# A change to a kernel

A Trainium2 kernel in raw Bass. Each change is traced through the code before it is run; then its result is given, and at the end why.

## The inputs

From the reference program:

~~~python
D_MODEL = 1024
BATCH = 1
SEQ = 256
DEPTH = 1
N_META = 16
EPS = 1e-6
D_HY = 512
HY_GROUPS = 8
HY_SHORT = 3
HY_EMB = 33
HY_BANDS = (HY_EMB - 1) // 2
HY_FFN = 64
HY_TARGET = 1e-2
HY_DECAY_HI = 0.3
HY_DECAY_LO = 1.5
D_RG = 1024
RG_HEADS = 8
RG_HEAD_DIM = D_RG // RG_HEADS
RG_CONV = 4
RG_C = 8.0
PEER_HEADS = 8
N_KEYS = 128
N_EXPERTS = N_KEYS * N_KEYS
D_KEY = 256
D_HALF = D_KEY // 2
PEER_TOPK = 16
PEER_CHUNK = 16
D_IN = 3 * D_HY + 2 * D_RG + 2 * D_MODEL
DEPTH_2 = 2
N_A = DEPTH_2 // 2
N_B = DEPTH_2 - N_A
HEAD_DIM = 64
CHUNK = 128
N_SG = 12
SG_WIDTH = N_SG * HEAD_DIM
DIL_PAIRS = ((128, 1), (512, 4), (2048, 16))
HEADS_PER_DIL = 4
N_DIL_HEADS = HEADS_PER_DIL * len(DIL_PAIRS)
DIL_Q_WIDTH = N_DIL_HEADS * HEAD_DIM
DIL_OUT_WIDTH = HEADS_PER_DIL * HEAD_DIM
N_MEM = 256
MEM_HEADS = 4
MEM_WIDTH = MEM_HEADS * HEAD_DIM
N_EXPERTS_2 = 16
N_EXPERT_GROUPS = 4
EXPERTS_PER_GROUP = N_EXPERTS_2 // N_EXPERT_GROUPS
TOP_K = 2
D_EXPERT = 1024
MOE_BLOCK = 128
def setup_inputs(seed=0):
    out = dict(first_inputs(seed))
    for name, value in second_inputs(seed + 1).items():
        if name != "x":
            out[name + "_2"] = value
    return out
def setup_inputs(seed=0):
    import zlib
    import numpy as np
    out = dict(_drawn_inputs(seed))
    spreads = {}
    factors = {'rg_gate_b': 4.338, 'sg_ln_g_2': 8.0, 'sg_ln_b_2': 8.0, 'hy_freq': 2.734}
    for name, (base, spread) in spreads.items():
        noise = np.random.default_rng([zlib.crc32(name.encode()), seed]).standard_normal(out[name].shape)
        drawn = base * np.exp(spread * noise) if base else spread * noise
        out[name] = __import__('jax').numpy.asarray(drawn.astype(out[name].dtype))
    for name, factor in factors.items():
        out[name] = (out[name] * factor).astype(out[name].dtype)
    return out
~~~

## The kernel

This version passes the check below. Parts that the changes do not touch are left out, as marked.

~~~python
import math
from contextlib import ExitStack
import numpy as np
import concourse.bass as bass
from concourse import mybir
F32 = mybir.dt.float32
U32 = mybir.dt.uint32
ALU = mybir.AluOpType
ACT = mybir.ActivationFunctionType
X_AXIS = mybir.AxisListType.X
P = 128
D = 1024
DC = D // P
T = 256
TT = T // P
NM = 16
L = T + NM
EPS = 1e-6
D_HY = 512
HT = D_HY // P
# ... lines 21 to 23 left out
RH = D_RG // P
RG_CONV = 4
RG_C = 8.0
D_IN = 3 * D_HY + 2 * D_RG + 2 * D
PROJ_TILES = D_IN // P
# ... lines 29 to 34 left out
PH = 8
NKEYS = 128
TOPK = 16
# ... lines 38 to 52 left out
ATT_SCALE = 1.0 / math.sqrt(HD)
BIG = 1e30
TWO_PI_HI = 6.28125
TWO_PI_LO = 2 * math.pi - TWO_PI_HI
# ... lines 57 to 63 stand in the diff
    COL[_name] = NCOLS
    NCOLS += _w
class Room:
    def __init__(self, total, at=0):
# ... lines 68 to 91 left out
class MemoryHeads:
    def __init__(self, K, sem, tile, xt, qt, sb, pt, stats, out, turn_banks, query_bank, score_banks, p_banks, value_bank):
        cut = K.cut
# ... lines 95 to 97 left out
        self.XT = cut(xt, P, DC, P)
# ... lines 99 to 103 left out
        self.s_mm = sem("heads_x_turned_queries_scores_p_turned_values")
        self.s_act = sem("heads_xT_qT_exps_pT")
        self.s_vec = sem("heads_max_out")
    def tensor_turn(self, pe):
        K, t = self.K, self.tile
        for n in range(2):
            for c in range(4):
                m = pe.transpose(K.bank[self.turn_banks[n]][:, c * P:(c + 1) * P], K.h_res[:, t, (4 * n + c) * P:(4 * n + c + 1) * P], K.ident)
            m.then_inc(self.s_mm, 1)
    def scalar_turned(self, act, a):
        for n in range(2):
            act.wait_ge(self.s_mm, HX_TURNED + n + 1)
            a.activation(self.XT[:, 4 * n:4 * n + 4, :], self.K.bank[self.turn_banks[n]][:, :].rearrange("p (a b) -> p a b", a=4),
                         ACT.Copy).then_inc(self.s_act, 1)
    def tensor_queries(self, te, pe):
# ... lines 119 to 125 left out
        m.then_inc(self.s_mm, 1)
    def scalar_queries(self, act, a):
        act.wait_ge(self.s_mm, HQ_MM)
        a.activation(self.QT, self.K.bank[self.query_bank][:, 0:MEM_PAIRS * P].rearrange("p (a b) -> p a b", a=MEM_PAIRS),
                     ACT.Copy).then_inc(self.s_act, 1)
    def tensor_scores(self, te, pe):
        K = self.K
        te.wait_ge(self.s_act, HQ_COPIED)
        for p in range(MEM_PAIRS):
            for j in range(2):
                r = slice(j * HD, (j + 1) * HD)
                m = pe.matmul(K.bank[self.score_banks[j]][:, p * T:(p + 1) * T], self.QT[r, p, :], K.MKT[0][r, p, :], start=True, stop=True)
                if p == MEM_PAIRS - 1:
                    m.then_inc(self.s_mm, 1)
    def vector_scores(self, ve, do, v):
        K = self.K
        do(v.memset(self.LSUM_ALL, 0.0))
        for j in range(2):
            ve.wait_ge(self.s_mm, HS_MM + j + 1)
# ... lines 145 to 147 left out
    def scalar_exps(self, act, a):
        for j in range(2):
            act.wait_ge(self.s_vec, H_MAX + j + 1)
            for p in range(MEM_PAIRS):
                a.activation(self.SB[:, j, p, :], self.SB[:, j, p, :], ACT.Exp, bias=self.NEGM[:, p, j:j + 1],
                             accum_out=self.LSUM[:, p, j:j + 1]).then_inc(self.s_act, 1)
    def tensor_p_turned(self, te, pe):
        K = self.K
        for j in range(2):
# ... lines 157 to 161 left out
            m.then_inc(self.s_mm, 1)
    def scalar_p_turned(self, act, a):
        for j in range(2):
            act.wait_ge(self.s_mm, HP_TURNED + j + 1)
            a.activation(self.PT[:, j, :, :], self.K.bank[self.p_banks[j]][:, :].rearrange("p (a b) -> p a b", a=2 * MEM_PAIRS),
                         ACT.Copy).then_inc(self.s_act, 1)
    def tensor_values(self, te, pe):
# ... lines 169 to 176 left out
        m.then_inc(self.s_mm, 1)
    def vector_values(self, ve, do, v):
        ve.wait_ge(self.s_act, HP_COPIED)
        do(v.reciprocal(self.RL_ALL, self.LSUM_ALL))
        ve.wait_ge(self.s_mm, HV_MM)
# ... lines 182 to 184 left out
def front_stage(K):
    nc, cut, bank, sem, d, ident, H = K.nc, K.cut, K.bank, K.sem, K.dram, K.ident, K.h_res
    v, a, pe = nc.vector, nc.scalar, nc.tensor
    R = TOPK
    UNITS = TT * PH
    HP = 2 * PH
# ... lines 191 to 196 stand in the diff
    scan = at.take(4 * RH * L)
    ring = at.take(2 * DC * 512)
    early = at.take(DC * D)
    spec = at.take(DC * D)
    nT = at.take(DC * L)
    tail = at.take((PROJ_TILES - T_RG) * T)
    gatew = at.take(4 * RH * P)
    ii = at.take(RH * L)
    th = at.take(RH * L)
    COLS = cut(at.take(NCOLS), P, NCOLS)
    SM = cut(at.take(290), P, 290)
    NT = cut(nT, P, DC, L)
    RING = [cut(ring + k * DC * 512, P, DC, 512) for k in range(2)]
# ... lines 210 to 228 left out
    ARG = cut(spec, HY_FFN, L)
    TURNS = cut(spec + L, HY_FFN, L)
    hc = spec + 2 * 3 * D_HY
    HCV = cut(hc, P, 3 * HT, L)
    YHY = cut(hc + HT * L, P, HT, T)
    hids = hc + 3 * HT * L
    ZT = cut(hids, HY_EMB, L)
    HID = cut(hids, P, L)
    assert hids + L <= nT
    GATEW = cut(gatew, P, 4 * RH, P)
    HYOUT = cut(gatew, P, HT, D)
    II = cut(ii, P, RH, L)
    YRG = cut(ii, P, DC, T)
    TH = cut(th, P, RH, L)
    DECAY = cut(ii, P, 2, 3, D_HY)
    RG, G1, G2 = (cut(tail + n * DC * T, P, DC, T) for n in range(3))
    W1, W2, HB = SM[0:HY_EMB, 0:64], SM[0:HY_FFN, 64:128], SM[0:HY_FFN, 128:132]
    LT = [SM[:, 140 + 16 * n:156 + 16 * n] for n in range(8)]
# ... lines 247 to 253 stand in the diff
    S = [cut(base, P, PH, 2, NKEYS) for base in (th, tail + DC * T)]
    S_FLAT = [cut(base, P, PH * 2 * NKEYS) for base in (th, tail + DC * T)]
    DIAG = cut(nT + D, P, R, HALF)
# ... lines 257 to 268 stand in the diff
    TIF = cut(mid.take(2 * R), P, 2, R)
    CS = cut(mid.take(R), P, R)
    CI = cut(mid.take(R), P, R).bitcast(U32)
    CJ = cut(mid.take(2 * R), P, 2, R).bitcast(U32)
    CF = cut(mid.take(2 * R), P, 2, R)
    E12 = cut(mid.take(2 * R), P, 2, R)
    late = Room(ii + RH * L, ii + D)
    DOTS, GELU, WGT = (cut(late.take(UNITS * R), P, UNITS, R) for n in range(3))
    IDX = cut(scan + DC * D, P, 4, R).bitcast(U32)
    EXPS = cut(scan + DC * D + 4 * R, P, 4, R)
    MEMT = cut(scan + KV_COLS, P, DC, T)
    WMEM = [cut(base, P, DC, MEM_W) for base in (scan + KV_COLS + DC * T, gatew)]
# ... lines 281 to 283 left out
    assert XT_0 >= tail + 5 * DC * P and XT_0 + DC * P <= tail + 3 * DC * T and WIN_A >= tail + D
# ... lines 285 to 292 left out
    PSS, PMS, PROOT, NEG, FSS = few[:, 0:4], few[:, 4:6], few[:, 6:8], few[:, 8:9], few[:, 10:12]
# ... lines 294 to 297 left out
    TURN_BANKS = ((6, 7), (0, 1))
    HY_BANKS = (6, 7, 2, 3)
    US_BANKS = ((4, 5), (6, 7), (2, 3))
    QUERIES = ((0, 0, 0, 2, 4, 5), (0, 0, 2, 4, 6, 7)) + tuple(
# ... lines 302 to 309 left out
    GROUPS = [(n * Q, n * Q + Q) for n in range(UNITS * QUADS - 1)]
# ... lines 311 to 314 left out
    slot_of, landed, freed = [], [], []
# ... lines 316 to 325 left out
        for g, (qt, k, lo, hi, _, _) in enumerate(QUERIES):
            if (qt, k) == (t, h // 2) and lo <= h % 2 * 2 < hi:
                return g + 1
    def col(name, n=0):
        return COLS[:, COL[name] + n:COL[name] + n + 1]
# ... lines 331 to 339 left out
    s_mm, s_ev = sem("mix_proj_mm"), sem("mix_proj")
# ... lines 341 to 348 left out
    s_hom, s_hg, s_rom, s_mg, s_wm, s_res = (sem("mix_" + n) for n in (
        "hyout_mm", "hyout_gated", "rgout_mm", "merged", "wout_mm", "residual"))
    s_gain, s_keys = sem("peer_gains_in"), sem("peer_keys_in")
    s_wq = [sem(f"peer_wq{k}_in") for k in range(4)]
    s_ones = sem("peer_diag_ones")
    s_psq, s_pms, s_proot, s_xf, s_tr, s_xt = (sem("peer_" + n) for n in ("squares", "meansq", "root", "xn", "turned", "xT"))
    s_qm, s_q, s_sm, s_s = sem("peer_q_mm"), sem("peer_qT"), sem("peer_score_mm"), sem("peer_scores")
    s_cs, s_neg, s_ex, s_idx = sem("peer_chosen"), sem("peer_minus_top"), sem("peer_exp"), sem("peer_indices")
# ... lines 357 to 367 left out
    with nc.Block() as block:
        @block.sync
        def _(sp):
            sp.dma_start(H[:, :, :], d["x"].rearrange("(m p) n -> p m n", p=P)).then_inc(s_x, 16)
# ... lines 372 to 379 left out
            def fill(b):
                if b >= 2:
                    sp.wait_ge(s_mm, b * 4 - 4)
# ... lines 383 to 391 left out
            sp.dma_start(HYOUT, d["hy_out"][0].rearrange("p (c n) -> p c n", c=HT)).then_inc(s_hyo, 16)
# ... lines 393 to 398 left out
            sp.dma_start(GF, d["g_ffn"].partition_broadcast(P)).then_inc(s_gain, 16)
# ... lines 400 to 402 left out
            sp.wait_ge(s_ymm, HT)
# ... lines 404 to 406 left out
            sp.dma_start(KEYS, d["keysT"]).then_inc(s_keys, 16)
# ... lines 408 to 425 left out
            sp.wait_ge(s_idx, UNITS)
            sp.wait_ge(s_xf, TT)
            sp.wait_ge(s_row[slot_of[-1]], landed[-1])
            sp.dma_start(WINA, d["w_in0"].rearrange("(c p) n -> p c n", p=P)[:, :, 512:1024]).then_inc(s_win_a, 16)
            sp.wait_ge(s_xf, TT + TT)
            for n, at, lo in (("b", WIN_B, 1024), ("c", WIN_C, 0)):
                sp.dma_start(cut(at, P, DC, 512), d["w_in0"].rearrange("(c p) n -> p c n", p=P)[:, :, lo:lo + 512]).then_inc(K.s_win[n], 16)
        @block.gpsimd
        def _(pool):
            nc.gpsimd.memset(ident, 0.0).then_inc(K.s_ident, 1)
            pool.wait_ge(K.s_ident, 1)
            nc.gpsimd.affine_select(out=ident, in_=ident, compare_op=ALU.not_equal, fill=1.0, base=0,
                                    pattern=[[-1, P]], channel_multiplier=1).then_inc(K.s_ident, 1)
            pool.wait_ge(s_x, 32)
            for k in range(2):
                for c, (t0, n) in ((0, TC[0]), (2, TC[2])):
                    for dst, src in ((DECAY, "decay"), (DFT, "dft")):
                        if c == 0:
                            pool.dma_start(dst[:, k, 0:2, :], d[src][k, 0:2 * P, :].rearrange(
                                "(c p) n -> p c n", p=P)).then_inc(s_dft, 16)
                        else:
# ... lines 447 to 459 stand in the diff
                        pool.wait_ge(s_qm, LAST_WITH[(slot_of[j] - 8) // 2])
                    nc.gpsimd.indirect_dma_start(SLOT[slot_of[j]], None, d["peer_uv"],
                                                 bass.IndirectOffsetOnAxis(IDX[:, u % 4, k:k + 1], 0)).then_inc(s_row[slot_of[j]], 16)
        @block.scalar
        def _(act):
# ... lines 465 to 468 left out
            for n, (m, p, src) in enumerate(((0, P, H[:, 0, :]), (2, NM, XN[0:NM, 2, :]))):
                a.activation(SQ[0:p, :], src, ACT.Square, accum_out=SS[0:p, m:m + 1]).then_inc(s_sq, 1)
# ... lines 471 to 474 left out
            a.activation(XN[0:NM, 2, :], XN[0:NM, 2, :], ACT.Copy, scale=RSTD[0:NM, 2:3]).then_inc(s_xnm, 1)
            act.wait_ge(s_cols, 16)
            for c in range(1, DC, 2):
                act.wait_ge(s_turn, c + 1)
                a.activation(NT[:, c, :], bank[4 + c % 3][:, 0:L], ACT.Copy, scale=col("gmix", c)).then_inc(s_nTa, 1)
            def tile_out(n):
                act.wait_ge(s_mm, n + 1)
                if n < T_RG:
                    a.activation(PA[:, n, :], bank[n if n < 4 else n % 2][:, 0:L], ACT.Identity, bias=col("pbias", n)).then_inc(s_ev, 1)
                elif n < T_G1:
                    a.activation(RG[:, n - T_RG, :], bank[n % 2][:, 0:T], ACT.Identity, bias=col("pbias", n)).then_inc(s_ev, 1)
                elif n < T_G2:
                    a.activation(G1[:, n - T_G1, :], bank[n % 2][:, 0:T], ACT.Sigmoid, bias=col("pbias", n)).then_inc(s_ev, 1)
                else:
                    t, m = divmod(n - T_G2, LATE_TILES)
                    a.activation(G2[:, m, t * P:(t + 1) * P], bank[n % 2][:, 0:P], ACT.Sigmoid,
                                 bias=col("pbias", T_G2 + m)).then_inc(s_ev, 1)
# ... lines 492 to 504 left out
            for n in range(6):
                act.wait_ge(s_kfm, n + 1)
                a.activation(KSP[0:FP, n // 3, n % 3, :], bank[4 + n % 4][0:FP, :], ACT.Copy).then_inc(s_ksp, 1)
            act.wait_ge(s_lamc, 1)
            act.wait_ge(s_one, 1)
            def gates_out(dr, h):
# ... lines 511 to 513 left out
                a.activation(out, bank[2 + n % 2][:, 0:L], ACT.Sigmoid, bias=col("gbias", n)).then_inc(s_ga, 1)
            def decay_tanh(dr):
                act.wait_ge(s_ga, dr * 2 * RH + RH)
                for h in range(RH):
                    c = dr * RH + h
                    a.activation(TH[:, h, :], RR[:, c, :], ACT.Tanh, scale=LAMC[:, c:c + 1]).then_inc(s_at, 1)
# ... lines 520 to 522 left out
            def inverse_exp(dr):
                other = RR[:, (1 - dr) * RH:(2 - dr) * RH, :]
                act.wait_ge(s_inv, 2 * dr + 1)
                a.activation(other, other, ACT.Exp, scale=-1.0).then_inc(s_inv, 1)
            def decay_exp(dr):
                for h in range(RH):
                    c = dr * RH + h
                    a.activation(RR[:, c, :], RR[:, c, :], ACT.Exp, scale=NLAMC[:, c:c + 1]).then_inc(s_at, 1)
# ... lines 531 to 551 left out
            tile_out(24)
            inverse_log(1)
            tile_out(25)
            inverse_exp(1)
            tile_out(26)
            decay_exp(1)
            tile_out(27)
            mult_root(1)
            act.wait_ge(s_ev, T_G1)
            a.activation(RG, RG, ACT.Gelu_apprx_tanh).then_inc(s_sg, 1)
            for n in range(T_G1, PROJ_TILES):
                tile_out(n)
# ... lines 564 to 581 stand in the diff
                if g >= 2:
                    act.wait_ge(s_sm, g)
                a.activation(QT[:, lo:hi, :], bank[b][:, lo * P:hi * P].rearrange("p (a b) -> p a b", b=P), ACT.Copy).then_inc(s_q, 1)
# ... lines 585 to 591 stand in the diff
                a.activation((K.MV if kind else K.MKT)[layer][:, i, :], bank[4 + j % 2][:, 0:T], ACT.Copy).then_inc(s_kv, 1)
            def exps(u):
                act.wait_ge(s_cs, u + 1)
                act.wait_ge(s_zero, 1)
                a.activation(NEG, CS[:, 0:1], ACT.Copy, scale=-1.0).then_inc(s_neg, 1)
                act.wait_ge(s_neg, u + 1)
                a.activation(EXPS[:, u % 4, :], CS, ACT.Exp, bias=NEG, accum_out=SUM[:, u:u + 1]).then_inc(s_ex, 1)
            def final_squares(t):
                act.wait_ge(s_s, NQ)
                act.wait_ge(s_kvm, NM_JOBS)
                for n in range(2):
                    act.wait_ge(s_h, 2 * t + n + 1)
                    a.activation(PROD[:, n * 512:(n + 1) * 512], H[:, t, n * 512:(n + 1) * 512], ACT.Square,
                                 accum_out=PSS[:, 2 * t + n:2 * t + n + 1]).then_inc(s_psq, 1)
# ... lines 606 to 623 stand in the diff
            act.wait_ge(s_ones, 2)
            for u in range(UNITS):
                for q in range(QUADS):
                    n = u * QUADS + q
                    for g in range(n, len(GROUPS) if n == UNITS * QUADS - 1 else n + 1):
                        lo, hi = GROUPS[g]
                        ks = slice(lo - u * R, hi - u * R)
                        act.wait_ge(s_dot, hi)
                        a.activation(GELU[:, u, ks], DOTS[:, u, ks], ACT.Gelu_apprx_tanh).then_inc(s_gel, 1)
                        act.wait_ge(s_wgt, g + 1)
                        for k in range(ks.start, ks.stop):
                            if u:
                                act.wait_ge(s_pv, (u - 1) * R + k + 1)
                            a.activation(DIAG[:, k, :], DIAG1, ACT.Copy, scale=WGT[:, u, k:k + 1]).then_inc(s_diag, 1)
                    if n - 1 in SCORES_AFTER:
                        scores_out(SCORES_AFTER[n - 1])
                    if n - 1 in QUERIES_AFTER:
                        queries_out(QUERIES_AFTER[n - 1])
                    if n - 1 in MEMORY_AFTER:
                        memory_out(MEMORY_AFTER[n - 1])
                    if n == 1:
                        exps(1)
# ... lines 646 to 654 stand in the diff
                        final_squares(0)
                    if n == TILE_0_OUT + 3:
                        final_root(0)
                    if n == HEADS_FROM + 1:
# ... lines 659 to 670 left out
        def _(te):
# ... lines 672 to 675 left out
            def tile(n):
                b, q = n // 4, n % 4
                lo, w = (0, L) if n < T_RG else (NM, T)
                if n >= T_G2:
                    t, m = divmod(n - T_G2, LATE_TILES)
                    b, lo, w = T_G2 // 4 + m // 4, NM + t * P, P
                if n >= 2:
                    te.wait_ge(s_ev, n - 1)
                for c in range(DC):
                    m = pe.matmul(bank[n % 2][:, 0:w], RING[b % 2][:, c, q * P:(q + 1) * P], NT[:, c, lo:lo + w],
                                  start=(c == 0), stop=(c == DC - 1))
                m.then_inc(s_mm, 1)
            def chunk_ready(c):
                te.wait_ge(s_nTa if c % 2 else s_nT, c // 2 + 1)
            def turn_chunk(c):
# ... lines 691 to 695 left out
                pe.transpose(bank[4 + c % 3][:, NM + P:L], XN[:, 1, cs], ident).then_inc(s_turn, 1)
# ... lines 697 to 702 left out
            for c in range(DC):
# ... lines 704 to 708 left out
                for n in range(4):
                    m = pe.matmul(bank[n][:, 0:L], RING[0][:, c, n * P:(n + 1) * P], NT[:, c, :], start=(c == 0), stop=(c == DC - 1))
                    if c == DC - 1:
                        m.then_inc(s_mm, 1)
# ... lines 713 to 755 left out
            te.wait_ge(s_u, HT)
# ... lines 757 to 773 left out
            for t in range(HT):
# ... lines 775 to 780 left out
            te.wait_ge(s_yhy, HT)
            te.wait_ge(s_hyo, 16)
            for o in range(DC):
                for c in range(HT):
                    m = pe.matmul(bank[HY_BANKS[o // 2]][:, (o % 2) * T:(o % 2 + 1) * T],
                                  HYOUT[:, c, o * P:(o + 1) * P], YHY[:, c, :], start=(c == 0), stop=(c == HT - 1))
                if o % 2:
                    m.then_inc(s_hom, 1)
            project(9)
# ... lines 790 to 795 stand in the diff
                                      start=(c == 0), stop=(c == DC - 1))
                    if o % 4 == 3:
                        m.then_inc(s_rom, 1)
            def w_out(t, n):
                te.wait_ge(s_mg, 2 * t + 2)
                for c in range(DC):
                    m = pe.matmul(bank[WO_BANKS[t][n]][:, :], G2[:, c, t * P:(t + 1) * P],
# ... lines 803 to 811 stand in the diff
                t, k, lo, hi, b, _ = QUERIES[g]
                te.wait_ge(s_wq[k], 16)
                te.wait_ge(s_xt, 2 * t + 2)
                if g >= 2:
                    te.wait_ge(s_q, g)
                for j in range(lo, hi):
                    for c in range(DC):
                        m = pe.matmul(bank[b][:, j * P:(j + 1) * P], WQ[k][:, c, j * P:(j + 1) * P], XT[t][:, c, :],
                                      start=(c == 0), stop=(c == DC - 1))
                m.then_inc(s_qm, 1)
            def scores(g):
                t, k, lo, hi, _, b = QUERIES[g]
                te.wait_ge(s_q, g + 1)
                if g >= 2:
                    te.wait_ge(s_s, g)
                for j in range(lo, hi):
                    m = pe.matmul(bank[b][:, j * P:(j + 1) * P], QT[:, j, :], KEYS[:, 4 * k + j, :], start=True, stop=True)
                m.then_inc(s_sm, 1)
            def memory(j):
                layer, kind, i = MEMORY[j]
                te.wait_ge(s_memw[kind], 16 * layer + (16 if kind else 32))
                if j < 2:
                    te.wait_ge(s_q, NQ)
                    te.wait_ge(s_s, NQ)
# ... lines 836 to 842 left out
            def last_sums(u, k):
                for half in range(2):
                    for j in range(2):
                        row = SLOT[slot_of[u * R + k + j]]
                        for lo in (0, HALF):
                            m = pe.matmul(bank[STRAIGHT[1][half]][lo:lo + HALF, :], DIAG[lo:lo + HALF, k + j, :],
                                          row[lo:lo + HALF, D + half * 512:D + (half + 1) * 512], start=False, stop=(j == 1))
                    m.then_inc(s_pv, 1)
            te.wait_ge(s_yrg, 2)
            te.wait_ge(s_rgo, 16)
            rg_out(0)
            te.wait_ge(s_wo, 16)
# ... lines 855 to 873 stand in the diff
            te.wait_ge(s_ev, PROJ_TILES + LATE_TILES)
            te.wait_ge(s_mg, 4)
            te.wait_ge(s_s, 2)
            for u in range(UNITS):
                t = u // PH
                if u == PH:
                    te.wait_ge(s_s, NQ)
                    te.wait_ge(s_kv, NM_JOBS)
                for k in range(0, R, 2):
                    n = u * QUADS + k // Q
                    if u * R + k == LAST:
                        keep_busy(pe, bank[6], ident, 8)
# ... lines 886 to 888 left out
                    te.wait_ge(s_diag, u * R + k + 2)
                    for half in range(2):
                        for j, banks in ((0, STRAIGHT), (1, CROSSED)):
                            row = SLOT[slot_of[u * R + k + j]]
                            for lo in (0, HALF):
                                to = HALF - lo if j else lo
                                m = pe.matmul(bank[banks[t][half]][to:to + HALF, :], DIAG[lo:lo + HALF, k + j, :],
                                              row[lo:lo + HALF, D + half * 512:D + (half + 1) * 512],
                                              start=(u % PH == 0 and k == 0),
                                              stop=(u * R + k == (PH * R - 2 if t == 0 else LAST - 2 if j else -1)))
                            if half:
                                m.then_inc(s_pv, 1)
                    if k % Q == Q - 2:
# ... lines 902 to 908 stand in the diff
                        if n in QUERIES_AFTER:
                            queries(QUERIES_AFTER[n])
                        if n in MEMORY_AFTER:
                            memory(MEMORY_AFTER[n])
                        if n == HEADS_FROM:
                            te.wait_ge(s_xf, TT + 1)
# ... lines 915 to 928 left out
        def _(ve):
# ... lines 930 to 935 left out
            v.memset(PSS, 0.0).then_inc(s_zero, 1)
            ve.wait_ge(s_x, 32)
            ve.wait_ge(s_ms, 1)
            v.tensor_tensor_reduce(XF[0], H[:, 1, :], H[:, 1, :], 1.0, 0.0, ALU.mult, ALU.add, SS[:, 1:2]).then_inc(s_sq1, 1)
# ... lines 940 to 945 left out
            for m in range(2):
                v.tensor_scalar(XN[:, m, :], H[:, m, :], RSTD[:, m:m + 1], None, ALU.mult).then_inc(s_xn, 1)
            ve.wait_ge(s_cols, 16)
            lam = COLS[:, COL["lam"]:COL["lam"] + 2 * RH]
            v.scalar_tensor_tensor(LT[0], lam, -1.0, lam, ALU.mult, ALU.min).then_inc(s_absl, 1)
# ... lines 951 to 957 left out
            for c in range(0, DC, 2):
                ve.wait_ge(s_turn, c + 1)
                v.tensor_scalar(NT[:, c, :], bank[4 + c % 3][:, 0:L], col("gmix", c), None, ALU.mult).then_inc(s_nT, 1)
# ... lines 961 to 987 left out
            for h in range(RH):
                ve.wait_ge(s_ev, h + 1)
                src = PA[:, T_RX + h, :]
                for j in range(RG_CONV):
                    if j:
                        ve.wait_ge(s_rgc, h * 8 + 2 * j)
                    for dr in range(2):
                        w = col("rgw", (dr * RG_CONV + j) * RH + h)
                        out = XC[:, dr * RH + h, :]
                        if j == 0:
                            v.tensor_scalar(out, src, w, col("rgb", dr * RH + h), ALU.mult, ALU.add).then_inc(s_rgc, 1)
# ... lines 999 to 1004 left out
            def short_conv(t):
                ve.wait_ge(s_ev, T_HY + t + 1)
                tile, out = PA[:, T_HY + t, :], HCV[:, t, :]
                v.tensor_scalar(out, tile, col("hyw", 3 * HT + t), col("hyb", t), ALU.mult, ALU.add).then_inc(s_hyc, 1)
# ... lines 1009 to 1016 left out
            ve.wait_ge(s_hyc, 6 * HT)
            for t in range(HT):
                v.tensor_tensor(HCV[:, t, :], HCV[:, t, :], HCV[:, HT + t, :], ALU.mult).then_inc(s_u, 1)
# ... lines 1020 to 1041 left out
            ve.wait_ge(s_hyc, 9 * HT)
# ... lines 1043 to 1066 left out
            ve.wait_ge(s_u, HT)
            for t in range(HT):
                ve.wait_ge(s_ymm, t // 2 * 2 + 2)
                do(v.scalar_tensor_tensor(YHY[:, t, :], HCV[:, t, NM:], col("skip", t),
                                          bank[4 + t // 2][:, (t % 2) * T:(t % 2 + 1) * T], ALU.mult, ALU.add))
                v.tensor_tensor(YHY[:, t, :], YHY[:, t, :], HCV[:, 2 * HT + t, NM:], ALU.mult).then_inc(s_yhy, 1)
# ... lines 1073 to 1083 left out
            def residual(t):
                for n in range(2):
                    ve.wait_ge(s_wm, 2 * t + n + 1)
                    o = H[:, t, n * 512:(n + 1) * 512]
                    v.tensor_tensor(o, o, bank[WO_BANKS[t][n]][:, :], ALU.add).then_inc(s_res, 1)
                ve.wait_ge(s_psq, 2 * t + 2)
# ... lines 1090 to 1094 left out
                v.scalar_tensor_tensor(XF[t], H[:, t, :], PROOT[:, t:t + 1], GF, ALU.mult, ALU.mult).then_inc(s_xf, 1)
            ve.wait_ge(s_ev, PROJ_TILES)
# ... lines 1097 to 1228 left out
class Router:
    def __init__(self, K, sem, at, layer, turn_banks, logit_bank, idle_bank, x_turned):
        cut = K.cut
        self.K, self.layer = K, layer
        self.turn_banks, self.logit_bank, self.idle_bank, self.XT = turn_banks, logit_bank, idle_bank, x_turned
# ... lines 1234 to 1240 left out
        self.s_mm, self.s_vec, self.s_xt = sem("router_products"), sem("router_weights_sums_logits_choice"), sem("router_xT_exp")
# ... lines 1242 to 1299 left out
    def scalar_exps(self, act, a):
        K = self.K
        act.wait_ge(self.s_vec, LOGITS_READ)
        for t in range(TT):
            a.activation(K.PRB[:, t, :], self.LGT[:, t, :], ACT.Exp, bias=K.NM_[:, t:t + 1],
                         accum_out=K.SUMS[:, t:t + 1]).then_inc(self.s_xt, 1)
# ... lines 1306 to 1353 left out
def gating_stage(K):
    nc, cut, bank, d, ident, H = K.nc, K.cut, K.bank, K.dram, K.ident, K.h_res
# ... lines 1356 to 1363 left out
    CHUNKS = {"a": (512, 1024), "b": (1024, 1536), "c": (0, 512)}
# ... lines 1365 to 1377 left out
    GMEAN, GSS, GRSTD = (stats[:, 48 + 4 * n:50 + 4 * n] for n in range(3))
# ... lines 1379 to 1390 left out
    XT = [cut(XT_0, P, DC, P), heads.XT]
# ... lines 1392 to 1411 left out
    s_res, s_mean, s_sq, s_var, s_root = (sem(n) for n in ("residual", "mean", "squares", "variance", "root"))
    s_zero = sem("zero")
    with nc.Block() as block:
# ... lines 1415 to 1449 left out
        def _(act):
            def leave(kind, i):
# ... lines 1452 to 1456 left out
                lo, hi = CHUNKS[kind]
                a.activation(UG[:, i, lo:hi], bank[JOB_BANKS[n]][:, :], ACT.Gelu).then_inc(s_pj, 1)
            def gate_squares(t):
                act.wait_ge(s_gmean, t + 1)
                a.activation(SCR[:, 0:SG_W], GV[:, t, :], ACT.Square, bias=GMEAN[:, t:t + 1],
                             accum_out=GSS[:, t:t + 1]).then_inc(s_gsq, 1)
# ... lines 1463 to 1642 left out
def dilated_stage(K):
    nc, cut, bank, d, ident, H = K.nc, K.cut, K.bank, K.dram, K.ident, K.h_res
# ... lines 1645 to 1664 left out
    XT = next_turned(K)
# ... lines 1666 to 1682 left out
    NEGM, LSUM, RL = (stats[:, 64 * n:64 * n + TT * HEADS].rearrange("p (t h) -> p t h", t=TT) for n in range(3))
# ... lines 1684 to 1706 left out
    s_res, s_mean, s_sq, s_var, s_root = (sem(n) for n in ("residual", "mean", "squares", "variance", "root"))
# ... lines 1708 to 1713 left out
    with nc.Block() as block:
# ... lines 1715 to 1744 left out
        def _(act):
# ... lines 1746 to 1755 left out
            def exps(p):
                for h in (2 * p, 2 * p + 1):
# ... lines 1758 to 1760 left out
                    for t in range(TT):
                        ks = keys_of(h, t)
                        act.wait_ge(s_sb, TT * n + t + 1)
                        a.activation(PB[:, h % 2, ks], SB[:, h % 2, ks], ACT.Exp, bias=NEGM[:, t, h:h + 1],
                                     accum_out=LSUM[:, t, h:h + 1]).then_inc(s_ex, 1)
            def turned(p):
                for h in (2 * p, 2 * p + 1):
                    n, there = len(blocks(h)), place(h)
                    act.wait_ge(s_tm, there + 1)
                    if there >= 2:
                        act.wait_ge(s_vm, there - 1)
                    a.activation(PT[:, h % 2, 0:n, :], bank[TURNED[h % 2]][:, 0:n * P].rearrange("p (a b) -> p a b", a=n),
                                 ACT.Copy).then_inc(s_pt, 1)
# ... lines 1774 to 1804 left out
        def _(te):
# ... lines 1806 to 1824 left out
            def scores(p):
                te.wait_ge(s_pj, job("q", p) + 1)
                for t in range(TT):
                    for h in (2 * p, 2 * p + 1):
                        r = slice(h % 2 * HD, (h % 2 + 1) * HD)
                        ks = keys_of(h, t)
                        keys = KT[r, p, 0:ks.stop - ks.start] if h < N_DH else MKT[r, p - DPAIRS, :]
                        if t == 0 and place(h) >= 2:
                            te.wait_ge(s_sc, place(h) - 1)
                        m = pe.matmul(bank[SCORES[h % 2]][:, ks], QT[r, p, t * P:(t + 1) * P], keys, start=True, stop=True)
                        if t == TT - 1:
                            m.then_inc(s_sm, 1)
            def turn(p):
                for h in (2 * p, 2 * p + 1):
                    te.wait_ge(s_ex, TT * place(h) + TT)
                    if place(h) >= 2:
                        te.wait_ge(s_pt, place(h) - 1)
                    for n in range(len(blocks(h))):
                        m = pe.transpose(bank[TURNED[h % 2]][:, n * P:(n + 1) * P], PB[:, h % 2, n * P:(n + 1) * P], ident)
                    m.then_inc(s_tm, 1)
# ... lines 1845 to 2025 left out
def moe_stage(K, layer):
    nc, cut, bank, d, ident, H = K.nc, K.cut, K.bank, K.dram, K.ident, K.h_res
# ... lines 2028 to 2042 left out
    HT = cut(at.take(DC * P), P, DC, P)
# ... lines 2044 to 2053 left out
    XT = next_turned(K)
# ... lines 2055 to 2065 left out
    s_xt = sem("next_x_turned")
# ... lines 2067 to 2092 left out
    with nc.Block() as block:
# ... lines 2094 to 2169 left out
        def _(te):
# ... lines 2171 to 2193 left out
            def visit(q, e):
# ... lines 2195 to 2214 left out
                pe.transpose(bank[6][:, P:T], PG[:, 1, :], ident).then_inc(s_pgm, 1)
# ... lines 2216 to 2225 left out
            if not last_layer:
                for t in range(TT):
                    te.wait_ge(s_fin, t + 1)
                    for c in range(DC):
                        x = pe.transpose(bank[4 + 2 * t + c // 4][:, c % 4 * P:(c % 4 + 1) * P], H[:, t, c * P:(c + 1) * P], ident)
                        if c % 4 == 3:
                            x.then_inc(s_xt, 1)
        @block.vector
        def _(ve):
# ... lines 2235 to 2251 left out
            def after_first():
                for t in range(TT):
                    v.tensor_scalar(Y[:, t, :], H[:, t, :], ALPHA, None, ALU.mult).then_inc(s_acc, 1)
# ... lines 2255 to 2312 left out
            for t in range(TT):
                ve.wait_ge(s_root, t + 1)
                do(v.reciprocal(RSTD[:, t:t + 1], RSTD[:, t:t + 1]))
                v.scalar_tensor_tensor(H[:, t, :], CENT[:, t, :], RSTD[:, t:t + 1], LB, ALU.mult, ALU.add).then_inc(s_fin, 1)
            if not last_layer:
                ve.wait_ge(s_xt, 2 * TT)
# ... lines 2319 to 2325 left out
def build(nc, dram, out):
    with ExitStack() as ctx:
# ... lines 2328 to 2330 left out
        K.bank = [ctx.enter_context(nc.psum_tensor(f"bank{i}", [P, 512], F32)) for i in range(8)]
        K.h_res = ctx.enter_context(nc.sbuf_tensor("h_res", [P, TT, D], F32))
        K.ident = ctx.enter_context(nc.sbuf_tensor("ident", [P, P], F32))[:, :]
        K.cols = 50900
        arena = ctx.enter_context(nc.sbuf_tensor("arena", [P, K.cols], F32))
        def cut(at, p, *shape):
            n = math.prod(shape)
            ap = arena[0:p, at:at + n]
            names = "abcd"[:len(shape)]
            if len(shape) == 1:
                return ap
            return ap.rearrange(f"p ({' '.join(names)}) -> p {' '.join(names)}", **dict(zip(names, shape)))
# ... lines 2343 to 2345 left out
        K.cut, K.clear_stale = cut, clear_stale
# ... lines 2347 to 2400 left out
def kernel(**inputs):
# ... lines 2402 to 2406 left out
    def tiles(a, n=P):
        return a.reshape(-1, n).T
# ... lines 2409 to 2416 left out
    x0, x1, vv = (w_in[:, k * D_HY:(k + 1) * D_HY] for k in range(3))
    rx, rg, mg = w_in[:, s_hy:s_hy + D_RG], w_in[:, s_hy + D_RG:s_hy + 2 * D_RG], w_in[:, s_hy + 2 * D_RG:]
    def hy(a):
        return _np.concatenate([a[..., 2 * D_HY:], a[..., D_HY:2 * D_HY], a[..., :D_HY]], -1)
# ... lines 2421 to 2427 stand in the diff
        "w_in": by_partition(_np.concatenate([rx, vv, x1, x0, rg, mg], 1), 512),
        "hy_w1": g["hy_w1"][0], "hy_w2": g["hy_w2"][0],
        "hy_bf": _np.stack([g["hy_b1"][0], fr[0], g["hy_b2"][0], fr[1]], 1),
        "hy_w3b": _np.concatenate([g["hy_w3"][0], g["hy_b3"]], 0),
# ... lines 2432 to 2435 left out
    arrays.update({
        "g_ffn": g["g_ffn"][0], "g_final": g["g_final"], "wq": by_partition(g["peer_wq"][0], 4 * P),
# ... lines 2438 to 2456 left out
    dram = {k[3:]: nc.dram_tensor(k, x.shape, _mybir.dt.from_np(x.dtype), kind="ExternalInput").ap() for k, x in arrays.items()}
# ... lines 2458 to 2461 left out
~~~

## The check

Each version is built for the chip and then run in the instruction-level simulator with its race detector on. The run must end, and the outputs must be finite and agree with the reference within bounds. A version can fail by a data race, a semaphore race, a deadlock, NaN or inf, wrong values, a read of memory that it has not written, or a refusal by the build. The simulator fills memory that was never written with NaN and refuses most reads of bytes that still belong to an earlier tile.

## Change 1, to the kernel above

~~~diff
--- before.py
+++ after.py
@@ -57,7 +57,7 @@
 ROUND = 1.5 * 2.0 ** 23
 PI_IN = 3.1415925
 _widths = (("gmix", DC), ("pbias", PROJ_TILES), ("hyw", 3 * 3 * HT), ("hyb", 3 * HT), ("rgw", 2 * RG_CONV * RH),
-           ("rgb", 2 * RH), ("gbias", 4 * RH), ("lam", 2 * RH), ("skip", HT))
+           ("rgb", 2 * RH), ("gbias", 4 * RH), ("lam", 2 * RH), ("skip", HT), ("gffn", DC))
 COL = {}
 NCOLS = 0
 for _name, _w in _widths:
@@ -191,6 +191,7 @@
     Q = 4
     QUADS = R // Q
     HALF = P // 2
+    EQ_BANK = 3
     SLOTS_FIRST, SLOTS_ALL, PICKS_FIRST = 8, 12, 48
     LATE_TILES = PROJ_TILES - T_G2
     at = Room(K.cols)
@@ -247,7 +248,8 @@
     LAMC, NLAMC = LT[6], LT[7]
     SS, RSTD = SM[:, 280:283], SM[:, 284:287]
     ONE = SM[:, 288:289]
-    SLOT = [cut(base + n * 2 * D, P, 2 * D) for base in (ring, early, spec) for n in range(4)]
+    SLOT = [cut(base + n * 2 * D, P, 2 * D) for base in (ring + DC * 512, ring, early, early + DC * 512, spec, spec + DC * 512)
+            for n in range(2)]
     WQ = [cut(base, P, DC, 4 * P) for base in (spec, spec + DC * 4 * P, scan, scan + DC * 4 * P)]
     XF = [cut(tail, P, D), cut(nT, P, D)]
     GF = cut(tail + D, P, D)
@@ -257,12 +259,12 @@
     KEYS = cut(gatew, P, HP, NKEYS)
     GL, PROD = cut(gatew, P, D), cut(gatew + D, P, D)
     XT = [cut(base, P, DC, P) for base in (gatew + 2 * D, tail + 2 * DC * T)]
-    JUNK = [cut(base, P, 2, 512) for base in (gatew + 2 * D, nT)]
+    JUNK = [cut(base, P, 2, 512) for base in (tail, nT)]
     SCR = cut(ii, P, D)
     assert HP * NKEYS == 2 * D and R * HALF == D
     mid = Room(gatew + 4 * RH * P, gatew + 3 * D)
     QT = cut(mid.take(4 * P), P, 4, P)
-    EQ = [cut(base, P, 2, R, R) for base in (ring + DC * 512, ii)]
+    EQ = [bank[EQ_BANK][:, :].rearrange("p (a b c) -> p a b c", a=2, b=R), cut(ii, P, 2, R, R)]
     CAND = cut(mid.take(R * R), P, R * R)
     TS = cut(mid.take(2 * R), P, 2, R)
     TI = cut(mid.take(2 * R), P, 2, R).bitcast(U32)
@@ -447,13 +449,14 @@
                             pool.dma_start(dst[0:n, k, 2, :], d[src][k, t0:L, :]).then_inc(s_dft, 16)
             nc.gpsimd.iota(IOTA, pattern=[[1, R]], base=0, channel_multiplier=0,
                            allow_small_or_imprecise_dtypes=True).then_inc(K.s_ident, 1)
-            pool.wait_ge(s_mm, PROJ_TILES + LATE_TILES)
             for u in range(UNITS):
                 pool.wait_ge(s_idx, u + 1)
                 for k in range(R):
                     j = u * R + k
                     if freed[j] is not None:
                         pool.wait_ge(s_pv, freed[j] + 1)
+                    elif slot_of[j] in (0, 2):
+                        pool.wait_ge(s_mm, PROJ_TILES + (slot_of[j] // 2 + 1) * LATE_TILES // 2)
                     elif slot_of[j] == 4:
                         pool.wait_ge(s_rom, 4)
                     elif slot_of[j] in (8, 10):
@@ -564,18 +567,19 @@
             for lo in (0, HALF):
                 a.activation(DIAG1[lo:lo + HALF, :], ident[lo:lo + HALF, lo:lo + HALF], ACT.Copy).then_inc(s_ones, 1)
             a.activation(WARM, ONE, ACT.Sqrt)
+            def squares(t, n):
+                act.wait_ge(s_res, 2 * t + n + 1)
+                a.activation(JUNK[t][:, n, :], H[:, t, n * 512:(n + 1) * 512], ACT.Square,
+                             accum_out=PSS[:, 2 * t + n:2 * t + n + 1]).then_inc(s_psq, 1)
             def root(t):
-                for n in range(2):
-                    act.wait_ge(s_res, 2 * t + n + 1)
-                    a.activation(JUNK[t][:, n, :], H[:, t, n * 512:(n + 1) * 512], ACT.Square,
-                                 accum_out=PSS[:, 2 * t + n:2 * t + n + 1]).then_inc(s_psq, 1)
                 act.wait_ge(s_pms, t + 1)
                 a.activation(PROOT[:, t:t + 1], PMS[:, t:t + 1], ACT.Sqrt).then_inc(s_proot, 1)
-            def turned(t):
-                for n in range(2):
-                    act.wait_ge(s_tr, 2 * t + n + 1)
-                    a.activation(XT[t][:, 4 * n:4 * n + 4, :], bank[TURN_BANKS[t][n]][:, :].rearrange("p (a b) -> p a b", a=4),
-                                 ACT.Copy).then_inc(s_xt, 1)
+            def turned(t, n):
+                act.wait_ge(s_tr, 2 * t + n + 1)
+                for c in range(4 * n, 4 * n + 4):
+                    m = a.activation(XT[t][:, c, :], bank[TURN_BANKS[t][n]][:, c % 4 * P:(c % 4 + 1) * P], ACT.Copy,
+                                     scale=col("gffn", c))
+                m.then_inc(s_xt, 1)
             def queries_out(g):
                 t, k, lo, hi, b, _ = QUERIES[g]
                 act.wait_ge(s_qm, g + 1)
@@ -585,7 +589,9 @@
             def scores_out(g):
                 t, k, lo, hi, _, b = QUERIES[g]
                 act.wait_ge(s_sm, g + 1)
-                a.activation(S_FLAT[t][:, k * 512 + lo * P:k * 512 + hi * P], bank[b][:, lo * P:hi * P], ACT.Copy).then_inc(s_s, 1)
+                act.wait_ge(s_xf, t + 1)
+                a.activation(S_FLAT[t][:, k * 512 + lo * P:k * 512 + hi * P], bank[b][:, lo * P:hi * P], ACT.Copy,
+                             scale=PROOT[:, t:t + 1]).then_inc(s_s, 1)
             def memory_out(j):
                 layer, kind, i = MEMORY[j]
                 act.wait_ge(s_kvm, j + 1)
@@ -606,18 +612,21 @@
             def final_root(t):
                 act.wait_ge(s_pms, TT + t + 1)
                 a.activation(FSS[:, t:t + 1], FSS[:, t:t + 1], ACT.Sqrt).then_inc(s_proot, 1)
+            squares(0, 0)
+            turned(0, 0)
+            turned(0, 1)
+            squares(0, 1)
             root(0)
+            queries_out(0)
+            scores_out(0)
             for n in range(PROJ_TILES, PROJ_TILES + 4):
                 tile_out(n)
-            turned(0)
-            tile_out(PROJ_TILES + 4)
-            queries_out(0)
-            tile_out(PROJ_TILES + 5)
-            scores_out(0)
             queries_out(1)
-            tile_out(PROJ_TILES + 6)
+            for n in range(PROJ_TILES + 4, PROJ_TILES + 6):
+                tile_out(n)
             scores_out(1)
-            tile_out(PROJ_TILES + 7)
+            for n in range(PROJ_TILES + 6, PROJ_TILES + LATE_TILES):
+                tile_out(n)
             exps(0)
             queries_out(2)
             scores_out(2)
@@ -646,9 +655,12 @@
                     if n == 3:
                         exps(2)
                     if n == 4:
+                        for half in range(2):
+                            squares(1, half)
                         root(1)
                     if n == 6:
-                        turned(1)
+                        for half in range(2):
+                            turned(1, half)
                     if u and q == 2 and u + 2 < UNITS:
                         exps(u + 2)
                     if n == TILE_0_OUT + 2:
@@ -790,6 +802,8 @@
             project(10)
             def rg_out(t):
                 for o in range(DC):
+                    if t and o == 4:
+                        te.wait_ge(s_idx, 1)
                     for c in range(DC):
                         m = pe.matmul(bank[RG_BANKS[t][o // 4]][:, o % 4 * P:(o % 4 + 1) * P],
                                       RGOUT[:, c, o * P:(o + 1) * P], YRG[:, c, t * P:(t + 1) * P],
@@ -803,9 +817,10 @@
                                   WOUT[:, c, n * 512:(n + 1) * 512], start=(c == 0), stop=(c == DC - 1))
                 m.then_inc(s_wm, 1)
             def turn(t):
-                te.wait_ge(s_xf, t + 1)
                 for c in range(DC):
-                    m = pe.transpose(bank[TURN_BANKS[t][c // 4]][:, c % 4 * P:(c % 4 + 1) * P], XF[t][:, c * P:(c + 1) * P], ident)
+                    if c % 4 == 0:
+                        te.wait_ge(s_res, 2 * t + c // 4 + 1)
+                    m = pe.transpose(bank[TURN_BANKS[t][c // 4]][:, c % 4 * P:(c % 4 + 1) * P], H[:, t, c * P:(c + 1) * P], ident)
                     if c % 4 == 3:
                         m.then_inc(s_tr, 1)
             def queries(g):
@@ -855,19 +870,18 @@
             te.wait_ge(s_hg, 4)
             w_out(0, 0)
             w_out(0, 1)
+            turn(0)
+            queries(0)
+            te.wait_ge(s_keys, 16)
+            scores(0)
             for n in range(PROJ_TILES, PROJ_TILES + 4):
                 tile(n)
-            te.wait_ge(s_res, 2)
-            turn(0)
-            tile(PROJ_TILES + 4)
-            queries(0)
-            tile(PROJ_TILES + 5)
-            te.wait_ge(s_keys, 16)
-            scores(0)
             queries(1)
-            tile(PROJ_TILES + 6)
+            for n in range(PROJ_TILES + 4, PROJ_TILES + 6):
+                tile(n)
             scores(1)
-            tile(PROJ_TILES + 7)
+            for n in range(PROJ_TILES + 6, PROJ_TILES + LATE_TILES):
+                tile(n)
             rg_out(1)
             queries(2)
             scores(2)
@@ -902,7 +916,6 @@
                         if n in (1, 2):
                             w_out(1, n - 1)
                         if n == 5:
-                            te.wait_ge(s_res, 4)
                             turn(1)
                         if n in SCORES_AFTER:
                             scores(SCORES_AFTER[n])
@@ -2421,7 +2434,7 @@
     cols = _np.concatenate([
         tiles(g["g_mix"]), _np.zeros((P, T_G1), _np.float32), tiles(g["b_gate"]), tiles(hy(g["hy_conv_w"][0])),
         tiles(hy(g["hy_conv_b"])), tiles(g["rg_conv_w"][0]), tiles(g["rg_conv_b"]), tiles(g["rg_gate_b"]),
-        tiles(g["rg_lambda"]), tiles(g["hy_skip"])], 1)
+        tiles(g["rg_lambda"]), tiles(g["hy_skip"]), tiles(g["g_ffn"])], 1)
     fr = g["hy_freq"][0]
     arrays = {
         "x": g["x"][0], "meta": g["meta"], "cols": cols,
~~~

### Trace

**Step 1. The hunks.**
- `_widths`, `COL`: one new column group, `("gffn", DC)`, so NCOLS grows by 8.
- `EQ_BANK = 3`; `EQ[0]` moves from `ring + DC*512` into PSUM bank 3.
- `SLOT`: the two ring halves are swapped.
- `JUNK[0]` moves from `gatew + 2*D` to `tail`.
- Pool: the single wait on s_mm is replaced by waits for slots 0 and 2.
- Scalar: `squares` split from `root`; `turned` per half with scale `gffn`; `scores_out` scales by PROOT after s_xf; the order is rearranged.
- TensorE: `rg_out(1)` waits for s_idx at o == 4; `turn` reads H after s_res; queries(0) and scores(0) precede the late tiles; a wait on s_res before turn(1) goes.
- Host: `cols` gains `tiles(g["g_ffn"])`.

**Step 2. Is the algebra still right?** Before, the transposed operand was XF = H·PROOT·GF. Now it is H alone. `turned` scales chunk c by `col("gffn", c)`, and after the transpose each partition is a feature, so that is a per-feature gain. `scores` uses `QT[:, j, :]` as stationary operand, so its output partitions are tokens; `scale=PROOT[:, t:t+1]` is then per token. The projection and the key product are linear with no printed bias. XF multiplies by PROOT, so PROOT is already the inverse root when s_xf rises; `act.wait_ge(s_xf, t + 1)` precedes the read. The values agree up to rounding.

**Step 3. Are the gain columns filled?** The widths end `skip, gffn`; the host list ends `hy_skip, g_ffn`, the same order. `g["g_ffn"]` reshaped by 128 and transposed is [128, 8], so column c holds features 128c to 128c+127, matching chunk c. Scalar has waited on `s_cols` long before. COLS is a room taken on its own, and 8 floats are 32 bytes per partition; the total is not printed. Whether a left-out cut reuses COLS cannot be told.

**Step 4. Ring and slots.** PROJ_TILES = 5632/128 = 44, T_G2 = 36, LATE_TILES = 8. Tiles 44 to 47 have m = 0..3, b = 9, hence RING[1]; tiles 48 to 51 have b = 10, hence RING[0]. Slots 0, 1 occupy RING[1] and slots 2, 3 RING[0], each 2048 of 4096 columns. Slot 0 waits s_mm ≥ 44 + 1·8//2 = 48, so tiles 0..47 are finished. Slot 2 waits 44 + 2·8//2 = 52. Slots 1 and 3 should follow on the same queue. Slot 4 still waits `s_rom` 4, slots 8 and 10 their query waits. The early and spec bases keep their old addresses. The removed wait is thus covered for every ring slot.

**Step 5. Late-tile order, TensorE against Scalar.** TensorE: w_out(0,0), w_out(0,1), turn(0), queries(0), scores(0), tiles 44-47, queries(1), tiles 48-49, scores(1), tiles 50-51, rg_out(1). Scalar: squares(0,0), turned(0,0), turned(0,1), squares(0,1), root(0), queries_out(0), scores_out(0), outs 44-47, queries_out(1), outs 48-49, scores_out(1), outs 50-51.

Does `squares(0,1)` behind `turned(0,1)` make a cycle? turn(0) needs s_res 1 then 2; Vector's residual(0) raises both before it waits for s_psq 2. s_tr 2 then arrives, squares(0,1) raises s_psq to 2, Vector proceeds to s_pms, root follows, then s_xf 1. TensorE meanwhile needs s_xt 2, already raised by `turned`. scores_out(0) needs s_sm 1 and s_xf 1. Tile 44 needs s_ev 43; tile 46 needs s_ev 45, raised by tile_out(44). No cycle among these lines. The loads for s_wq[0] and s_keys are on lines partly left out; a wait there on a late tile cannot be excluded.

**Step 6. Banks 4 to 7 with the earlier queries.** turn(0) fills 6 and 7, whose HY output was gated by s_hg 4. queries(0) uses 4, scores(0) 5. queries(1) writes 6 without a g wait, but it follows `te.wait_ge(s_xt, 2)`, raised after Scalar read 6 and 7; scores(1) writes 7 after s_q 2. If WO_BANKS[0] share any of these, s_res 1 and 2 show Vector has read each half before its transpose quarter, and queries(0) comes after both. Late tiles stay in 0 and 1.

**Step 7. EQ[0] in bank 3.** Vector may write fp32 to PSUM, so the dtype is legal. The Trainium skill's PSUM page warns that two PSUM tensor inputs in one Vector instruction read the second as zeros; EQ's consumers are left out, but the printed shapes TIF, CF and CI are all SBUF cuts, leaving EQ as the only PSUM one. GpSimd's printed code never touches EQ.

Who else touches bank 3? HY_BANKS' fourth group ended by s_hg 4. From turn(0) to tile 51 TensorE writes 6, 7, 4, 5, 0, 1 only. rg_out(1) may land there, and the new `if t and o == 4: te.wait_ge(s_idx, 1)` guards its second half. RG_BANKS is left out; the placement of the wait fits bank 3 in the second half. Does s_idx 1 cover EQ[0]'s last read? In the old layout EQ[0] lay in old slot 2, and Pool wrote that slot after `s_idx` 1; so that edge already protected it, and EQ[0] could serve only unit 0. Later banks on TensorE come after the wait.

**Step 8. Can the s_idx wait deadlock?** Unit 0's choice needs scores_out(0), issued before rg_out(1). EQ[0] is separate from EQ[1] at `ii`, where YRG lives until rg_out(1) ends, so unit 0's choice is meant to precede that. If Vector waited for s_rom 4 before the choice there would be a cycle; lines 1097 on are left out, and nothing printed shows it. Pool's slot 2 wait at s_mm 52 is met before rg_out(1), and slot 4's s_rom 4 after it.

**Step 9. JUNK[0] at tail.** It holds columns tail..tail+1023, the same as XF[0] and the first half of RG; GF starts at tail+D. RG's last use feeds YRG, and s_yrg precedes rg_out(0), w_out and s_res. XF[0] is written after Vector's wait for s_psq 2, so both squares have ended. XT[0] at gatew+2D no longer shares with JUNK[0], which permits squares(0,1) after turned(0,1).

**Step 10. Tile 1.** squares(1) at n == 4 writes nT after all tiles; turn(1) at n == 5 waits s_res 3 and 4 itself, replacing the removed wait. XT[1] overlays G2; s_tr 3 comes behind both w_out(1) calls, and matmuls complete in program order. s_psq reaches 4 before final_squares adds to it.

**Step 11. Weighing.** No printed line produces a fault. Residual risks are the unseen Vector order (a deadlock), unseen bank tables (a race), and a top-k flip through rounding. The riskiest new access is EQ[0] in bank 3, closed by `te.wait_ge(s_idx, 1)`. The version is expected to pass.

Verdict before the run: it passes the check (chance of passing: 79 in 100).

### Result

The version passed the check. It also gave the right result on a Trainium2 chip.

## Why change 1 passed

A near version failed with a data race:

~~~text
RaceCondition: Single-core race (core 0)
WRITE(arena) without proper synchronization with prior op READ(arena) which is PE instruction #703, but this WRITE is only synchronized with PE instructions through #686. The current op is SDMA packets on SWDGE queue 0 (qPoolDynamic) engines 0,1,2,3,4,5,6,7,8,9,10,11,12,13,14,15 (#8 on engine 0).
Prior Instruction I-3218 :  PE Matmult wait:S[mix_proj]>=47 out=[dt.float32@bank0_set:[[512, 128], [1, 128]]] in=[dt.float32@arena_set+33424:[[50900, 128], [1, 128]], dt.float32@arena_set+8704:[[50900, 128], [1, 128]]] start_tensor_calc=True stop_tensor_calc=False tile_size=(128, 128) tile_position=(0, 0) 
[cut]
~~~

From that version to this one:

~~~diff
--- before.py
+++ after.py
@@ -249,5 +249,6 @@
     SS, RSTD = SM[:, 280:283], SM[:, 284:287]
     ONE = SM[:, 288:289]
-    SLOT = [cut(base + n * 2 * D, P, 2 * D) for base in (ring, early, spec) for n in range(4)]
+    SLOT = [cut(base + n * 2 * D, P, 2 * D) for base in (ring + DC * 512, ring, early, early + DC * 512, spec, spec + DC * 512)
+            for n in range(2)]
     WQ = [cut(base, P, DC, 4 * P) for base in (spec, spec + DC * 4 * P, scan, scan + DC * 4 * P)]
     XF = [cut(tail, P, D), cut(nT, P, D)]
~~~

The riskiest place is the Pool queue's early gathers into the projection ring. The removed `pool.wait_ge(s_mm, PROJ_TILES + LATE_TILES)` held them all until s_mm 52. The new wait releases slot 0 at 44 + 1·8//2 = 48 and slot 2 at 52. After s_mm 48, tiles 48 to 51 still read RING[0], because `b` is 10 and `RING[b % 2]` applies; tiles 44 to 47 read RING[1]. Slot 0 is therefore safe only because the new `SLOT` list starts at `ring + DC * 512`, which is RING[1].

The near version kept slot 0 at `ring`, which is RING[0]. Its message fits: PE #703 waits `S[mix_proj]>=47`, so it is tile 48 (`s_ev, n - 1`). Its operand at 8704 is `ring` (scan takes 4·8·272 = 8704). Its other operand, 33424, is NT at 33280 + 16 + 128. The write is ordered only through #686, which is tile 47's last matmul: queries(1) adds 2·8 = 16, so 703 is the next.

The deciding rule comes from the code and the message: a gather may overwrite a ring half only after a semaphore count that covers its last matmul read.

The trace in hindsight. The forecast was right. Step 4 decided it, pairing "Slot 0 waits s_mm ≥ 44 + 1·8//2 = 48" with RING[1], and slot 2 at 52 with RING[0]; both recount correctly. Left-out lines carried step 7 (RG_BANKS and EQ's consumers), step 8 (Vector's order before the choice), step 9 (RG's last use) and the lines for loads in step 5; step 4's "should follow" for slots 1 and 3 rests on the unprinted `slot_of`. The pass settles the doubts about a deadlock in the simulator and about values on this input; the chip result is stated as right too.

To carry over. When one wait on a ring buffer is split into earlier per-slot waits, map each slot's address to the ring half and check that its semaphore count covers that half's last reader.
